# A change to a kernel

A Trainium2 kernel in raw Bass. Each change is traced through the code before it is run; then its result is given, and at the end why.

## The inputs

From the reference program:

~~~python
D_MODEL = 1024
BATCH = 1
SEQ = 256
DEPTH = 2
HEAD_DIM = 64
N_ATTN_HEADS = 8
N_KV_HEADS = 2
GQA_GROUP = N_ATTN_HEADS // N_KV_HEADS
ATTN_WIDTH = N_ATTN_HEADS * HEAD_DIM
KV_WIDTH = N_KV_HEADS * HEAD_DIM
ROPE_DIM = HEAD_DIM // 4
ROPE_THETA = 500000.0
DILATED_PATTERNS = ((128, 1), (512, 4), (2048, 16))
ATTN_BLOCK = 128
SSM_HEAD_DIM = 64
SSM_HEADS = 16
SSM_INNER = SSM_HEADS * SSM_HEAD_DIM
SSM_GROUPS = 2
D_STATE = 128
CONV_WIDTH = 4
CHUNK = 128
CONV_CH = SSM_INNER + 2 * SSM_GROUPS * D_STATE
MIX_WIDTH = ATTN_WIDTH + SSM_INNER
Q_END = ATTN_WIDTH
K_END = Q_END + KV_WIDTH
V_END = K_END + KV_WIDTH
Z_END = V_END + SSM_INNER
XBC_END = Z_END + CONV_CH
IN_PROJ = XBC_END + SSM_HEADS
FFN_HIDDEN = ((8 * D_MODEL + 3 * 256 - 1) // (3 * 256)) * 256
EPS = 1e-5
DEPTH_2 = 4
N_HEADS = D_MODEL // HEAD_DIM
D_FF = 2816
NORM_EPS = 1e-6
N_MIXERS = 3
REL_BUCKETS = 32
REL_MAX_DIST = 1024
QBLK = 128
A_KV_HEADS = 2
A_WINDOW = 128
B_KV_GROUPS = 4
CMP_LEN = 32
def setup_inputs(seed=0):
    out = dict(first_inputs(seed))
    for name, value in second_inputs(seed + 1).items():
        if name != "x":
            out[name + "_2"] = value
    return out
def setup_inputs(seed=0):
    import zlib
    import numpy as np
    out = dict(_drawn_inputs(seed))
    spreads = {}
    factors = {}
    for name, (base, spread) in spreads.items():
        noise = np.random.default_rng([zlib.crc32(name.encode()), seed]).standard_normal(out[name].shape)
        drawn = base * np.exp(spread * noise) if base else spread * noise
        out[name] = __import__('jax').numpy.asarray(drawn.astype(out[name].dtype))
    for name, factor in factors.items():
        out[name] = (out[name] * factor).astype(out[name].dtype)
    return out
~~~

## The kernel

This version passes the check below. Parts that the changes do not touch are left out, as marked.

~~~python
import math
from contextlib import ExitStack
import numpy as np
import concourse.bass as bass
from concourse import mybir
F32 = mybir.dt.float32
F32R = mybir.dt.float32r
I32 = mybir.dt.int32
ALU = mybir.AluOpType
ACT = mybir.ActivationFunctionType
AX_X = mybir.AxisListType.X
P = 128
SEQ = 256
NT = SEQ // P
D = 1024
KT = D // P
# ... lines 17 to 121 left out
def build_block(nc, T, out, stages):
    a = b = units = pairs = proj = gains = dups = outs = pre = post = 0
    for k, s in enumerate(stages):
        s.k = k
        s.a0, s.b0, s.unit0, s.pair0, s.proj0 = a, b, units, pairs, proj
        s.gain0, s.dup0, s.out0, s.pre, s.post = gains, dups, outs, pre, post
        outs += s.kind != "final"
        pre += s.kind != "final"
# ... lines 130 to 142 left out
    with ctx:
# ... lines 144 to 149 left out
        xT_hi, xT_lo = sb("xT_hi", [P, KT, SEQ], F32R), sb("xT_lo", [P, KT, SEQ], F32R)
# ... lines 151 to 246 left out
        acc = ctx.enter_context(nc.psum_tensor("acc", [P, 4, 512], F32))
# ... lines 248 to 261 left out
        turned, turn_hi, turn_lo = sem("turned"), sem("turn_hi"), sem("turn_lo")
# ... lines 263 to 327 left out
        def hi_slot_a(act, n, width=256, par=None):
# ... lines 329 to 332 left out
            nc.scalar.activation(a_view(hi_a, par)[:, :, 0:width], a_view(raw_a, par)[:, :, 0:width],
                                 ACT.Copy).then_inc(a_hi, 1)
# ... lines 335 to 339 left out
            par = n % 2 if par is None else par
            dve.wait_ge(a_hi, n + 1)
            nc.vector.tensor_tensor(a_view(lo_a, par)[:, :, 0:width], a_view(raw_a, par)[:, :, 0:width],
                                    a_view(hi_a, par)[:, :, 0:width].bitcast(F32), ALU.subtract).then_inc(a_lo, 1)
        def hi_slot_b(act, m, par):
            act.wait_ge(b_full[par], fills(m, par, 16))
            if not isinstance(m, int) or m >= 2:
                act.wait_ge(b_used, m - 1)
            nc.scalar.activation(hi_b[:, par, :], raw_b[:, par, :], ACT.Copy).then_inc(b_hi, 1)
        def lo_slot_b(dve, m, par):
            dve.wait_ge(b_hi, m + 1)
            nc.vector.tensor_tensor(lo_b[:, par, :], raw_b[:, par, :], hi_b[:, par, :].bitcast(F32),
                                    ALU.subtract).then_inc(b_lo, 1)
        def ahead_a(split, eng, n):
            s, i = stage_slot(n)
            if s is not None:
                split(eng, n, 256 if s.kind == "ffn" else slot_words(s, i))
        turn_bank = acc[:, :, :].rearrange("p (t h) (k c) -> p t h k c", t=NT, k=4)
        turn_others = [gu[:, 0, :], gu[:, 1, :], tp[:, 0, :], tp[:, 1, :]]
        def turn_y_pe(pe, L):
            for tt in range(NT):
                pe.wait_ge(yn_ready, 2 * L + tt + 1)
                for kt in range(KT):
                    mm = nc.tensor.transpose(turn_others[kt // 2][:, (kt % 2) * 256 + tt * P:(kt % 2) * 256 + (tt + 1) * P],
                                             y[:, tt, kt * P:(kt + 1) * P], ident)
                    if tt and kt % 2:
                        mm.then_inc(yturned, 1)
        def turn_y_act(act, L, col):
            for q in range(4):
                act.wait_ge(yturned, 4 * L + q + 1)
                for e in range(2):
                    kt = 2 * q + e
                    ins = nc.scalar.activation(oT_hi[:, 4 + kt, :], turn_others[q][:, e * 256:(e + 1) * 256],
                                               ACT.Copy, scale=col(kt))
                ins.then_inc(yturn_hi, 1)
        def turn_y_dve(dve, L, col):
            for q in range(4):
                dve.wait_ge(yturn_hi, 4 * L + q + 1)
                for e in range(2):
                    kt = 2 * q + e
                    ins = nc.vector.scalar_tensor_tensor(oT_lo[:, 4 + kt, :], turn_others[q][:, e * 256:(e + 1) * 256],
                                                         col(kt), oT_hi[:, 4 + kt, :].bitcast(F32), ALU.mult, ALU.subtract)
                ins.then_inc(yturn_lo, 1)
        def col(k, r):
            return cols[:, k, r:r + 1]
        def pre_col(s):
            if s.kind == "hybrid":
                return lambda kt: col(1, 8 * s.layer + kt)
            if s.kind == "ffn" and s.block == 1:
                return lambda kt: col(1, 16 + 8 * s.layer + kt)
            which = 2 if s.kind != "ffn" else 4 * s.half
            r = (s.layer % 2) * 48 + which * 8
            return lambda kt: col(2 + s.layer // 2, r + kt)
        def eps_of(s):
            return EPS1 if s.kind == "hybrid" or (s.kind == "ffn" and s.block == 1) or s.kind == "final" else EPS2
        def post_gain(s):
            return T["norm_g_2"][s.layer, 3 if s.kind != "ffn" else 1 + 4 * s.half]
        def wait_x(eng, s, t, h):
            if s.k:
                eng.wait_ge(x_ready[t], 2 * (s.k - 1) + h + 1)
            elif t == 0 and h == 0:
                eng.wait_ge(loaded, 16 * LOADS)
                eng.wait_ge(setup_dve, 1)
        def keep_warm(n):
            for _ in range(n):
                nc.tensor.matmul(tp[:, 0, 0:P], ident, C("flip"), start=True, stop=True)
        def pre_pe(pe, s):
            for t in range(NT):
                for h in range(2):
                    wait_x(pe, s, t, h)
                    if s.k == 0 and t == 0 and h == 0:
                        pe.wait_ge(bias_row_ready, 1)
                    for kt in range(4 * h, 4 * h + 4):
                        mm = nc.tensor.transpose(turn_bank[:, t, h, kt % 4, :], x[:, t, kt * P:(kt + 1) * P], ident)
                    mm.then_inc(turned, 1)
        def pre_act(act, s):
            col = pre_col(s)
            for t in range(NT):
                for h in range(2):
                    act.wait_ge(turned, 4 * s.pre + 2 * t + h + 1)
# ... lines 420 to 428 stand in the diff
        def square_x(act, s, t):
            wait_x(act, s, t, 1)
            act.drain()
            nc.scalar.activation(junk, x[:, t, :], ACT.Square, scale=D ** -0.5, accum_out=ssx[:, t:t + 1]).then_inc(sq_act, 1)
        def by_t(v):
            return v.rearrange("p (t c) -> p t c", t=NT)
        def rows_act(act, s):
            act.wait_ge(rb_ps, s.pre + 1)
            nc.scalar.activation(rb, tp[:, 1, 0:256], ACT.Copy).then_inc(rb_ready, 1)
# ... lines 438 to 444 stand in the diff
                ins.then_inc(turn_lo, 1)
            dve.wait_ge(rstdx_ready, 2 * s.pre + 2)
            if s.kind == "B":
                nc.vector.tensor_scalar(nrstdx, rstdx, -1.0, None, ALU.mult)
            for t in range(NT):
                ins = nc.vector.tensor_scalar(diag[:, t, :], ident, rstdx[:, t:t + 1], None, ALU.mult)
            ins.then_inc(diag_ready, 1)
            if s.kind == "ffn":
                lo_slot_b(dve, s.b0, 0)
            ahead_a(lo_slot_a, dve, s.a0 + 1)
        def rows_pe(pe, s):
            pe.wait_ge(diag_ready, s.pre + 1)
            for t in range(NT):
                mm = nc.tensor.matmul(tp[:, 1, t * P:(t + 1) * P], ones, diag[:, t, :], start=True, stop=True)
            mm.then_inc(rb_ps, 1)
        def added_norm(s):
            return not (s.kind == "hybrid" or (s.kind == "ffn" and s.block == 1))
        def wait_out(eng, s, t, c):
            if 2 * t + c < 3:
                eng.wait_ge(out_done, 3 * s.out0 + 2 * t + c + 1)
            elif s.kind == "ffn":
                eng.wait_ge(b_used, s.b0 + FT)
            else:
                eng.wait_ge(a_used, s.a0 + KINDS[s.kind][1])
        def post_act(act, s):
            if not added_norm(s):
                return
            scale = D ** -0.5 * (2 if s.kind == "ffn" else 1)
            for t in range(NT):
                for c in range(2):
                    wait_out(act, s, t, c)
                    nc.scalar.activation(junk[:, c * 512:(c + 1) * 512], acc[:, 2 * t + c, :], ACT.Square, scale=scale,
                                         accum_out=ssy[:, 2 * t + c:2 * t + c + 1]).then_inc(post_sq, 1)
                act.drain()
        def post_dve(dve, s):
            def half(v, t, c):
                return v[:, t, c * 512:(c + 1) * 512]
            if not added_norm(s):
                for t in range(NT):
                    for c in range(2):
                        wait_out(dve, s, t, c)
                        if s.kind == "ffn":
                            ins = nc.vector.scalar_tensor_tensor(half(x, t, c), acc[:, 2 * t + c, :], rstdx[:, t:t + 1], half(x, t, c),
                                                                 ALU.mult, ALU.add)
                        else:
                            ins = nc.vector.tensor_tensor(half(x, t, c), acc[:, 2 * t + c, :], half(x, t, c), ALU.add)
                        ins.then_inc(x_ready[t], 1)
                return
            e = 4 * s.post
            dve.wait_ge(gain_full, 16 * (s.gain0 + 1))
            for t in range(NT):
                dve.wait_ge(post_sq, e + 2 * t + 1)
                nc.vector.tensor_tensor(half(xn, t, 0), acc[:, 2 * t, :], gain_b[:, 0:512], ALU.mult)
                dve.wait_ge(post_sq, e + 2 * t + 2)
                nc.vector.tensor_tensor(half(xn, t, 1), acc[:, 2 * t + 1, :], gain_b[:, 512:1024], ALU.mult)
                dve.wait_ge(rstdy_ready, 2 * s.post + t + 1)
                dve.drain()
                for c in range(2):
                    nc.vector.scalar_tensor_tensor(half(x, t, c), half(xn, t, c), rstdy[:, t:t + 1], half(x, t, c),
                                                   ALU.mult, ALU.add).then_inc(x_ready[t], 1)
# ... lines 505 to 515 stand in the diff
                                                  start=(part == 0 and e == 0 and kt == 0), stop=(part == 2 and e == 1 and kt == KT - 1))
            return mm
        def ffn_in_pe(pe, s, n, m, pa, pm, first=False):
            pe.wait_ge(a_hi, n + 1)
            if not isinstance(m, int) or m >= 2:
                pe.wait_ge(hid_ready, m - 1)
            w_hi, w_lo = a_view(hi_a, pa), a_view(lo_a, pa)
# ... lines 523 to 528 stand in the diff
                for kt in range(KT):
                    w = w_hi[:, kt, e * P:(e + 1) * P]
                    nc.tensor.matmul(o, w, xT_hi[:, kt, :], start=(kt == 0), stop=False)
                    nc.tensor.matmul(o, w, xT_lo[:, kt, :], start=False, stop=False)
                if e == 0:
                    pe.wait_ge(a_lo, n + 1)
                for kt in range(KT):
                    mm = nc.tensor.matmul(o, w_lo[:, kt, e * P:(e + 1) * P], xT_hi[:, kt, :], start=False, stop=(kt == KT - 1))
            mm.then_inc(a_used, 1)
        def down_pe(lhs_hi, lhs_lo, w_hi, w_lo, start, stop):
            for t in range(NT):
                for c in range(2):
                    for i, (l, w) in enumerate(((lhs_hi, w_hi), (lhs_hi, w_lo), (lhs_lo, w_hi))):
                        mm = nc.tensor.matmul(acc[:, 2 * t + c, :], l[:, t * P:(t + 1) * P], w[:, c * 512:(c + 1) * 512],
                                              start=(start and i == 0), stop=(stop and i == 2))
                    if stop and 2 * t + c < 3:
                        mm.then_inc(out_done, 1)
            return mm
        def ffn_out_pe(pe, m, pm, start=False, stop=False):
            pe.wait_ge(hid_lo, m + 1)
            pe.wait_ge(b_lo, m + 1)
            down_pe(h_hi[:, pm, :], h_lo[:, pm, :], hi_b[:, pm, :], lo_b[:, pm, :], start, stop).then_inc(b_used, 1)
        def ffn_pe(pe, s):
            pre_pe(pe, s)
            ffn_in_pe(pe, s, s.a0, s.b0, s.a0 % 2, 0, first=True)
            ffn_in_pe(pe, s, s.a0 + 1, s.b0 + 1, (s.a0 + 1) % 2, 1)
            ffn_out_pe(pe, s.b0, 0, start=True)
            with pe.Fori(1, FT // 2 - 1) as i:
                for e in range(2):
                    ffn_in_pe(pe, s, 2 * i + (s.a0 + e), 2 * i + (s.b0 + e), (s.a0 + e) % 2, e)
                    ffn_out_pe(pe, 2 * i + (s.b0 + e - 1), 1 - e)
            ffn_in_pe(pe, s, s.a0 + FT - 2, s.b0 + FT - 2, s.a0 % 2, 0)
            ffn_out_pe(pe, s.b0 + FT - 3, 1)
            ffn_in_pe(pe, s, s.a0 + FT - 1, s.b0 + FT - 1, (s.a0 + 1) % 2, 1)
            ffn_last_pe(pe, s)
        def ffn_last_pe(pe, s):
            def bank_pe(pm, t, c, stop):
                w = slice(c * 512, (c + 1) * 512)
                for i, (l, r) in enumerate(((h_hi, hi_b), (h_hi, lo_b), (h_lo, hi_b))):
                    mm = nc.tensor.matmul(acc[:, 2 * t + c, :], l[:, pm, t * P:(t + 1) * P], r[:, pm, w],
                                          start=False, stop=(stop and i == 2))
                return mm
            m = s.b0 + FT - 2
            pe.wait_ge(hid_lo, m + 1)
            pe.wait_ge(b_lo, m + 1)
            for t, c in ((0, 0), (0, 1), (1, 0)):
                bank_pe(0, t, c, False)
            pe.wait_ge(hid_lo, m + 2)
            pe.wait_ge(b_lo, m + 2)
            for c in range(2):
                bank_pe(1, 0, c, True).then_inc(out_done, 1)
            bank_pe(0, 1, 1, False).then_inc(b_used, 1)
            bank_pe(1, 1, 0, True).then_inc(out_done, 1)
            bank_pe(1, 1, 1, True).then_inc(b_used, 1)
        def ffn_tile_act(act, n, m, pa, pm, more_a, more_b):
            act.wait_ge(hid_scaled, m + 1)
            if not isinstance(m, int) or m >= 2:
                act.wait_ge(hid_ready, m - 1)
            nc.scalar.activation(sg[:, pm, :], gs[:, pm, :], ACT.Silu).then_inc(hid_gate, 1)
            act.wait_ge(hid_ready, m + 1)
            if not isinstance(m, int) or m >= 2:
                act.wait_ge(b_used, m - 1)
            nc.scalar.activation(h_hi[:, pm, :], hh32[:, pm, :], ACT.Copy).then_inc(hid_hi, 1)
            if more_a:
                hi_slot_a(act, n + 2, par=pa)
            if more_b:
                hi_slot_b(act, m + 1, 1 - pm)
        def ffn_tile_dve(dve, n, m, pa, pm, more_a, more_b):
            dve.wait_ge(a_used, n + 1)
            nc.vector.tensor_tensor(gs[:, pm, :], gu[:, pm, 0:256], rb, ALU.mult).then_inc(hid_scaled, 1)
            dve.wait_ge(hid_gate, m + 1)
            if not isinstance(m, int) or m >= 2:
                dve.wait_ge(hid_lo, m - 1)
                dve.wait_ge(hid_hi, m - 1)
            nc.vector.tensor_tensor(hh32[:, pm, :], sg[:, pm, :], gu[:, pm, 256:512], ALU.mult).then_inc(hid_ready, 1)
            dve.wait_ge(hid_hi, m + 1)
            nc.vector.tensor_tensor(h_lo[:, pm, :], hh32[:, pm, :], h_hi[:, pm, :].bitcast(F32), ALU.subtract)\
                .then_inc(hid_lo, 1)
            if more_a and more_b:
                lo_slot_a(dve, n + 2, par=pa)
            if more_b:
                lo_slot_b(dve, m + 1, 1 - pm)
        def ffn_tiles(eng, s, tile):
            def pair(i, more_a, end):
                for e in range(2):
                    tile(eng, 2 * i + (s.a0 + e), 2 * i + (s.b0 + e), (s.a0 + e) % 2, e, more_a, not (end and e))
            pair(0, True, False)
            with eng.Fori(1, FT // 2 - 1) as i:
                pair(i, True, False)
            pair(FT // 2 - 1, s.a0 + FT < A_TOTAL, True)
        def ffn_act(act, s):
            pre_act(act, s)
            hi_slot_b(act, s.b0, 0)
            rows_act(act, s)
            ffn_tiles(act, s, ffn_tile_act)
            post_act(act, s)
        def ffn_dve(dve, s):
            pre_dve(dve, s)
            dve.wait_ge(rb_ready, s.pre + 1)
            ffn_tiles(dve, s, ffn_tile_dve)
            post_dve(dve, s)
        def ffn_sync(sp, s):
            if s.block == 1:
                gate, up, down = T["w_gate"][s.layer], T["w_up"][s.layer], T["w_down"][s.layer]
                up0 = 0
            else:
                gate = up = T["ffn_w_in_2"][s.layer, s.half]
                down, up0 = T["ffn_w_out_2"][s.layer, s.half], FF
            gate = gate.rearrange("(k p) n -> p k n", p=P)
            up = up.rearrange("(k p) n -> p k n", p=P)
            def tile(n, m, j, pa, pm):
                dst = a_view(raw_a, pa)
                if not isinstance(n, int) or n >= 2:
                    sp.wait_ge(a_lo, n - 1)
                sp.dma_start(dst[:, :, 0:P], gate[:, :, bass.ds(j * P, P)]).then_inc(a_full[pa], 16)
                sp.dma_start(dst[:, :, P:2 * P], up[:, :, bass.ds(j * P + up0, P)]).then_inc(a_full[pa], 16)
                if not isinstance(m, int) or m >= 2:
                    sp.wait_ge(b_lo, m - 1)
                sp.dma_start(raw_b[:, pm, :], down[bass.ds(j * P, P), :]).then_inc(b_full[pm], 16)
            for e in range(2):
                tile(s.a0 + e, s.b0 + e, e, (s.a0 + e) % 2, e)
            with sp.Fori(1, FT // 2) as i:
                for e in range(2):
                    tile(2 * i + (s.a0 + e), 2 * i + (s.b0 + e), 2 * i + e, (s.a0 + e) % 2, e)
            if s.block == 2:
                load_gain(sp, s, post_gain(s))
        def load_gain(sp, s, row):
            for t in range(NT):
                sp.wait_ge(x_ready[t], 2 * (s.k - 1 if s.kind == "final" else s.k))
            sp.dma_start(gain_b, row.partition_broadcast(P)).then_inc(gain_full, 16)
        def mixer_sync(sp, s):
            if s.kind == "B":
                for m in range(2):
                    for c in (0, HD):
                        sp.dma_start(w2dup[:, m, :, c:c + HD], T["b_cmp_w2_2"][0, m].rearrange("(e p) d -> p e d", p=P))\
                            .then_inc(w2_full, 16)
            for i in range(KINDS[s.kind][1]):
                n = s.a0 + i
                if n >= 2:
                    sp.wait_ge(a_lo, n - 1)
                for k0, width, src in slot_sources(s, i):
                    sp.dma_start(a_view(raw_a, n)[:, k0:k0 + 4, 0:width], src).then_inc(a_full[n % 2], 16)
            if s.kind != "hybrid":
                load_gain(sp, s, post_gain(s))
        def proj_modes(s):
            return {"hybrid": [{"q": "f", "kv": "m", "xbc": "f"}.get(kind, "t") for kind, _ in HY_SLOTS], "A": "fmfff",
                    "B": "ffff" + "ff" + "f" + "t" + "f" + "t" + "t", "C": "fft" * 4}[s.kind]
        def proj_pe(pe, s, i):
            n, p, mode, width = s.a0 + i, s.proj0 + i, proj_modes(s)[i], slot_words(s, i)
            bank = gu[:, p % 2, :]
            w_hi, w_lo = a_view(hi_a, n), a_view(lo_a, n)
            jobs = []
            if mode == "f":
                jobs = [("f", e * 256, e * P, P) for e in range(2)]
            elif mode == "m":
                jobs = [("f", 0, 0, P)] + [("t", 256 + t * P, P, P, t) for t in range(NT)]
            else:
                jobs = [("t", t * 256, 0, width, t) for t in range(NT)]
            pe.wait_ge(a_lo, n + 1)
            if p >= 2:
# ... lines 689 to 694 stand in the diff
                for kt in range(KT):
                    wh, wl = w_hi[:, kt, c0:c0 + w], w_lo[:, kt, c0:c0 + w]
                    first, last = kt == 0, kt == KT - 1
                    if job[0] == "f":
                        o = bank[:, o0:o0 + 256]
                        nc.tensor.matmul(o, wh, xT_hi[:, kt, :], start=first, stop=False)
                        nc.tensor.matmul(o, wh, xT_lo[:, kt, :], start=False, stop=False)
                        mm = nc.tensor.matmul(o, wl, xT_hi[:, kt, :], start=False, stop=last)
                    else:
                        o, t = bank[:, o0:o0 + w], job[4]
                        xh, xl = xT_hi[:, kt, t * P:(t + 1) * P], xT_lo[:, kt, t * P:(t + 1) * P]
                        nc.tensor.matmul(o, xh, wh, start=first, stop=False)
                        nc.tensor.matmul(o, xh, wl, start=False, stop=False)
                        mm = nc.tensor.matmul(o, xl, wh, start=False, stop=last)
            mm.then_inc(a_used, 1)
        def proj_done(eng, p):
            eng.wait_ge(proj_out[p % 2], p // 2 + 1)
        def evacuate(eng, s, i, copy):
            n, p = s.a0 + i, s.proj0 + i
            eng.wait_ge(a_used, n + 1)
            copy(gu[:, p % 2, :]).then_inc(proj_out[p % 2], 1)
        def scaled(out, bank, rows=slice(0, P)):
            n = out.shape[1]
            return nc.vector.tensor_tensor(out, bank.rearrange("p (u t) -> p u t", u=n),
                                           rb[rows, :].unsqueeze(1).broadcast_to([out.shape[0], n, SEQ]), ALU.mult)
        def by_token(out, bank, func=ACT.Copy, factor=None):
            for t in range(NT):
                ins = nc.scalar.activation(out[:, t, :], bank[:, t, :], func, scale=(rstdx if factor is None else factor)[:, t:t + 1])
            return ins
        def out_pe(pe, s, slots):
            n_out = OUT_SLOTS[s.kind]
            first = s.a0 + KINDS[s.kind][1] - n_out
            for r in slots:
                n = first + r
                if s.kind == "hybrid" and r >= 2:
                    pe.wait_ge(yturn_lo, 4 * s.layer + r - 1)
                else:
                    pe.wait_ge(o_lo, s.pair0 + 2 * r + 2)
                pe.wait_ge(a_lo, n + 1)
                if r == n_out - 1:
                    last_out_pe(s, n, r).then_inc(a_used, 1)
                    continue
                for e in range(2):
                    k = 2 * r + e
                    mm = down_pe(oT_hi[:, k, :], oT_lo[:, k, :], hi_a[:, n % 2, e * D:(e + 1) * D],
                                 lo_a[:, n % 2, e * D:(e + 1) * D], k == 0, False)
                mm.then_inc(a_used, 1)
        def last_out_pe(s, n, r):
            for t in range(NT):
                for c in range(2):
                    for e in range(2):
                        k = 2 * r + e
                        l_hi, l_lo = oT_hi[:, k, t * P:(t + 1) * P], oT_lo[:, k, t * P:(t + 1) * P]
                        w = slice(e * D + c * 512, e * D + (c + 1) * 512)
                        w_hi, w_lo = hi_a[:, n % 2, w], lo_a[:, n % 2, w]
                        for i, (l, w) in enumerate(((l_hi, w_hi), (l_hi, w_lo), (l_lo, w_hi))):
                            mm = nc.tensor.matmul(acc[:, 2 * t + c, :], l, w, start=False, stop=(e == 1 and i == 2))
                    if 2 * t + c < 3:
                        mm.then_inc(out_done, 1)
            return mm
        def out_split(split, eng, s, slots=None):
            n_out = OUT_SLOTS[s.kind]
            first = s.a0 + KINDS[s.kind][1] - n_out
            for r in slots or range(0 if s.kind == "hybrid" else 2, n_out):
                if split is lo_slot_a and r == n_out - 1:
                    continue
                ahead_a(split, eng, first + r + 2)
        def unit(s, w):
            if s.kind == "hybrid":
                g = 2 * w // (H1 // KV1)
                return w, 0, kT1[:, g, :], (v1, g * HD, g * HD), C("dilated").unsqueeze(1).broadcast_to([P, 2, 384])
            if s.kind == "A":
                g = 2 * w // 8
                return w, 0, kT2[:, g, :], (v2, g * HD, g * HD), bias[:, 2 * w:2 * w + 2, :]
            if s.kind == "B":
                u, br = w // 2, w % 2
                g = 2 * u // 4
                return u, br, kT2[:, 4 * br + g, :], (v2b, 256 * br + g * HD, 256 * br + g * HD), bias[:, 2 * u:2 * u + 2, :]
            return w, 0, kT2[:, w, :], (v2, 2 * w * HD, (2 * w + 1) * HD), bias[:, 2 * w:2 * w + 2, :]
        def branches(s):
# ... lines 775 to 857 left out
        def attention_act(act, s, steps):
            W, nb = n_units(s), branches(s)
            for k in steps:
                if 0 <= k - 2 < W:
                    g = s.unit0 + k - 2
                    act.wait_ge(pt_ready, 2 * split_units(s, k - 2) - 1)
                    nc.scalar.activation(probT[:, g % 2, 0:512], gu[:, 0, :], ACT.Copy).then_inc(pt_act, 1)
# ... lines 865 to 878 left out
                if 0 <= k - 2 < W and (k - 2) % nb == nb - 1:
# ... lines 880 to 882 left out
                    nc.scalar.activation(oT_hi[:, u, :], tp[:, o % 2, 0:256], ACT.Copy).then_inc(o_hi, 1)
# ... lines 884 to 1067 left out
        def woven_proj_pe(pe, s, i):
# ... lines 1069 to 1073 left out
            for e in range(2):
                o, half = bank[:, e * 256:e * 256 + width], slice(e * P, (e + 1) * P)
                for kt in range(KT):
# ... lines 1077 to 1079 left out
                    if mode == "f":
                        wh, wl = w_hi[:, kt, half], w_lo[:, kt, half]
                        nc.tensor.matmul(o, wh, xT_hi[:, kt, :], start=first, stop=False)
                        nc.tensor.matmul(o, wh, xT_lo[:, kt, :], start=False, stop=False)
                        mm = nc.tensor.matmul(o, wl, xT_hi[:, kt, :], start=False, stop=last)
                    else:
                        xh, xl = xT_hi[:, kt, half], xT_lo[:, kt, half]
# ... lines 1087 to 1154 left out
        def turned_act(act, s, w):
            g = s.unit0 + w
            act.wait_ge(pt_whole, woven_units(s, w))
            nc.scalar.activation(probT[:, g % 2, :], turn_flat, ACT.Copy).then_inc(pt_act, 1)
        def values_act(act, s, w):
            act.wait_ge(o_ready, s.pair0 + w + 1)
            nc.scalar.activation(oT_hi[:, w, :], tp[:, 1, 256:512], ACT.Copy).then_inc(o_hi, 1)
# ... lines 1162 to 1176 left out
        def ac_dve(dve, s):
# ... lines 1178 to 1180 left out
            dve.wait_ge(rb_ready, s.pre + 1)
# ... lines 1182 to 1288 left out
        def b_act(act, s):
            pre_act(act, s)
            rows_act(act, s)
            for i in range(11):
# ... lines 1293 to 1300 left out
                if i in (3, 5):
                    m = (i - 3) // 2
                    act.wait_ge(z_ready, m + 1)
                    nc.scalar.activation(oT_hi[:, 4 * m:4 * m + 4, :], zpos[m].rearrange("p (k t) -> p k t", k=4), ACT.Copy)\
# ... lines 1305 to 1316 left out
            nc.scalar.activation(hid2, acc[:, 0, 0:P], ACT.Copy).then_inc(hid_out, 1)
            act.wait_ge(cmp_kv, 1)
            for h in range(2):
                r = slice(64 * h, 64 * h + 64)
                ins = nc.scalar.activation(kcd[r, :, h, :], gu[r, 0, 0:64].rearrange("p (g n) -> p g n", g=BG), ACT.Copy)
            ins.then_inc(ckv_out, 1)
            act.wait_ge(cmp_kv, 2)
            nc.scalar.activation(vcb, gu[:, 1, 0:256].rearrange("p (g n) -> p g n", g=BG), ACT.Copy).then_inc(ckv_out, 1)
# ... lines 1325 to 1327 left out
            for q in range(2):
                act.wait_ge(cmp_pt, q + 1)
                nc.scalar.activation(pcT[:, 2 * q:2 * q + 2, :], tp[:, q, :].rearrange("p (g t) -> p g t", g=2),
                                     ACT.Copy).then_inc(cmp_pt_out, 1)
# ... lines 1332 to 1334 left out
        def b_dve(dve, s):
            pre_dve(dve, s)
            nc.vector.memset(kcd, 0.0)
            dve.wait_ge(rb_ready, s.pre + 1)
# ... lines 1339 to 1515 left out
        def hybrid_act(act, s):
# ... lines 1517 to 1519 left out
            for i in range(1, KINDS[s.kind][1]):
                for h in range(2):
# ... lines 1522 to 1549 left out
                    if p == 21:
                        act.wait_ge(bc_ps, L + 1)
                        nc.scalar.activation(btok, acc[:, 2, 0:256].rearrange("p (g n) -> p g n", g=2), ACT.Copy)
                        nc.scalar.activation(cbT, acc[:, 3, :].rearrange("p (c g l) -> p c g l", c=2, g=2), ACT.Copy).then_inc(bc_out, 1)
                        silu_act(act, s, 5)
                    if p == 25:
                        act.wait_ge(state_ps, L + 1)
                        nc.scalar.activation(st0, tp[:, :, :].rearrange("p g n -> p (g n)"), ACT.Copy).then_inc(state_out, 1)
# ... lines 1558 to 1573 left out
        def tap_act(act, s, i, r):
            proj_done(act, s.proj0 + i)
            for e in range(2):
                k = 2 * r + e
                ins = nc.scalar.activation(conv[:, k, :], upad[:, e, 3:259], ACT.Identity,
                                           bias=col(0, 96 + CT * s.layer + k), scale=col(0, 4 * CT * s.layer + 3 * CT + k))
# ... lines 1580 to 1595 left out
        def ssm_col(s):
            return lambda kt: col(1, 32 + 8 * s.layer + kt)
        def hybrid_dve(dve, s):
# ... lines 1599 to 1601 left out
            dve.wait_ge(rb_ready, s.pre + 1)
# ... lines 1603 to 1688 left out
        def taps_dve(dve, s, i):
            L = s.layer
            dve.wait_ge(tap3, 6 * L + (i - 4) % 6 + 1)
            for tap in range(3):
                for e in range(2):
                    k = 2 * i + e
                    ins = nc.vector.scalar_tensor_tensor(conv[:, k, :], upad[:, e, tap:tap + 256],
                                                         col(0, 4 * CT * L + CT * tap + k), conv[:, k, :],
# ... lines 1697 to 1771 left out
        def pre_pool(pool, s):
            for t in range(NT):
                pool.wait_ge(sq_act, 2 * s.pre + t + 1)
# ... lines 1775 to 1801 left out
        def final_act(act, s):
            for t in range(NT):
                wait_x(act, s, t, 1)
                act.drain()
                nc.scalar.activation(junk, x[:, t, :], ACT.Square, scale=D ** -0.5, accum_out=ssx[:, t:t + 1]).then_inc(final_sq, 1)
            for b in range(4, 8):
                act.wait_ge(flip_ready, b + 1)
                flip_out(lambda o, i: nc.scalar.activation(o, i, ACT.Copy), b).then_inc(flip_act, 1)
# ... lines 1810 to 1845 left out
        def setup_dve_(dve):
# ... lines 1847 to 1864 left out
            for part in two_pi:
                nc.vector.scalar_tensor_tensor(arg, turns_, -part, arg, ALU.mult, ALU.add)
# ... lines 1867 to 1946 left out
~~~

## The check

Each version is built for the chip and then run in the instruction-level simulator with its race detector on. The run must end, and the outputs must be finite and agree with the reference within bounds. A version can fail by a data race, a semaphore race, a deadlock, NaN or inf, wrong values, a read of memory that it has not written, or a refusal by the build. The simulator fills memory that was never written with NaN and refuses most reads of bytes that still belong to an earlier tile.

## Change 1, to the kernel above

~~~diff
--- before.py
+++ after.py
@@ -420,9 +420,9 @@
                     if t == 0 and h == 0 and s.k == 0:
                         wait_x(act, s, 0, 0)
                     for kt in range(4 * h, 4 * h + 4):
-                        ins = nc.scalar.activation(xT_hi[:, kt, t * P:(t + 1) * P], turn_bank[:, t, h, kt % 4, :],
-                                                   ACT.Copy, scale=col(kt))
-                    ins.then_inc(turn_hi, 1)
+                        nc.scalar.activation(xT_hi[:, kt, t * P:(t + 1) * P], turn_bank[:, t, h, kt % 4, :],
+                                             ACT.Copy, scale=col(kt)).then_inc(turn_hi, 1)
+            for t in range(NT):
                 square_x(act, s, t)
             if s.k and stages[s.k - 1].kind in ("A", "C", "hybrid"):
                 ahead_a(hi_slot_a, act, s.a0 + 1)
@@ -438,7 +438,7 @@
         def pre_dve(dve, s):
             col = pre_col(s)
             for h in range(2):
-                dve.wait_ge(turn_hi, 4 * s.pre + 2 + h + 1)
+                dve.wait_ge(turn_hi, 16 * s.pre + 8 + 4 * h + 4)
                 for kt in range(4 * h, 4 * h + 4):
                     ins = nc.vector.scalar_tensor_tensor(by_t(xT_lo[:, kt, :]), turn_bank[:, :, h, kt % 4, :],
                                                          col(kt), by_t(xT_hi[:, kt, :].bitcast(F32)), ALU.mult, ALU.subtract)
@@ -505,11 +505,11 @@
         def first_products(pe, s, bank, w_hi, w_lo):
             for part in range(3):
                 for q in range(2):
-                    if part == 2 and q == 1:
-                        rows_pe(pe, s)
-                    if part != 1:
-                        pe.wait_ge((turn_hi, None, turn_lo)[part], (4 * s.pre + 2 + q + 1, None, 2 * s.pre + q + 1)[part])
+                    if part == 2:
+                        pe.wait_ge(turn_lo, 2 * s.pre + q + 1)
                     for kt in range(4 * q, 4 * q + 4):
+                        if part == 0:
+                            pe.wait_ge(turn_hi, 16 * s.pre + 8 + kt + 1)
                         for e in range(2):
                             w = (w_lo if part == 1 else w_hi)[:, kt, e * P:(e + 1) * P]
                             mm = nc.tensor.matmul(bank[:, e * 256:(e + 1) * 256], w, (xT_lo if part == 2 else xT_hi)[:, kt, :],
@@ -523,6 +523,7 @@
             if first:
                 pe.wait_ge(a_lo, n + 1)
                 first_products(pe, s, gu[:, pm, :], w_hi, w_lo).then_inc(a_used, 1)
+                rows_pe(pe, s)
                 return
             for e in range(2):
                 o = gu[:, pm, e * 256:(e + 1) * 256]
@@ -689,6 +690,7 @@
                 proj_done(pe, p - 2)
             if i == 0:
                 first_products(pe, s, bank, w_hi, w_lo).then_inc(a_used, 1)
+                rows_pe(pe, s)
                 return
             for job in jobs:
                 o0, c0, w = job[1:4]
~~~

### Trace

1. The diff, hunk by hunk.
 - `pre_act`: `turn_hi` goes from one increment per (t, h) to one per (t, h, kt). Both `square_x` calls move behind all copies from `turn_bank` (four `acc` banks) into `xT_hi`.
 - `pre_dve`: the `turn_hi` threshold becomes `16 * s.pre + 8 + 4 * h + 4`.
 - `first_products`: `rows_pe` leaves part 2, the part 0 wait moves inside the kt loop, and the part 2 wait on `turn_lo` keeps its value.
 - `ffn_in_pe`, `proj_pe`: `rows_pe(pe, s)` is called after `first_products(...).then_inc(a_used, 1)`. It touches `diag_ready`, `rb_ps` and `tp[:, 1, 0:256]`.

2. `turn_hi` counts. The loops are t, then h, then kt over four. With `s.pre` = 0, t=0 gives 1..4 for kt 0..3 and 5..8 for kt 4..7; t=1 gives 9..12 and 13..16. A stage therefore adds 16. At `s.pre` = 1 the first increment is 17, at `s.pre` = 7 it is 113. No printed line other than these copies increments `turn_hi`, and every increment comes from one queue, which the Trainium skill's PSUM page calls strict FIFO for ScalarE. No different set of increments can meet a threshold.

3. DVE threshold. For `s.pre` = 0, h=0 waits 12 and h=1 waits 16. DVE h=0 reads `turn_bank[:, :, 0, ...]`, which is `acc` banks 0 and 2, and `xT_hi[:, 0..3, :]`. At 12 ACT has finished t=0 entirely and t=1, h=0, so both token halves of kt 0..3 are written. Can ACT collide on a bank? ACT's remaining copies read t=1, h=1, which is bank 3. DVE h=1 reads banks 1 and 3 only after 16. For `s.pre` = 7 the values are 124 and 128, against a stage range of 113..128. The banks stay disjoint.

4. PE threshold. Part 0 at kt waits `16 * s.pre + 8 + kt + 1`: kt=0 waits 9, kt=3 waits 12, kt=7 waits 16. The moving operand `xT_hi[:, kt, :]` spans 256 tokens. Increment 9+kt is the t=1 copy of that kt, and the t=0 copy was increment kt+1, so both halves are present. Part 1 reads `xT_hi` at all kt after part 0 has passed 16. Part 2 reads `xT_lo` after `turn_lo` 2*pre+1 and 2*pre+2, whose increments on DVE are untouched.

5. Accumulation flags. `start` is still only at part 0, e 0, kt 0, and `stop` at part 2, e 1, kt 7. The removed `rows_pe` wrote `tp` bank 1 in the middle of the `gu` group; now it writes after the group. Neither order shares a bank with `gu`, and the returned `mm` carrying `a_used` is the same last product.

6. Does a later `rows_pe` make a wait cycle? PE finishes `first_products` on `a_lo`, `turn_hi`, `turn_lo` and, in projections, `proj_done(pe, p - 2)`. None of those needs `rb_ps` of this stage: `turn_lo` comes in `pre_dve` before its `rstdx_ready` wait. Then `rows_pe` waits `diag_ready`, which needs `rstdx_ready`, fed from `sq_act` through the pool. `square_x` waits only on `x_ready` and drains, after copies that need `turned`, which `pre_pe` posts ahead of `first_products`. ACT reaches `rows_act` after `pre_act` and, in an ffn, `hi_slot_b`, which asks for a load and older `b_used`. DVE waits `rb_ready` only after posting `diag_ready`. The chain runs one way.

7. Second slot. In `pre_dve`, `ahead_a(lo_slot_a, dve, s.a0 + 1)` waits on `a_hi`. In the printed lines its producer is `ahead_a(hi_slot_a, ...)` in `pre_act`, for previous A, C or hybrid stages, or the preceding ffn's `hi_slot_a(act, n + 2)`. In that tail n+2 reaches `a0 + FT` and `a0 + FT + 1`, the next stage's first two slots. None of these producers waits for `rows_pe` of the new stage.

8. Formerly `a_used` for slot `a0` implied that PE had passed `diag_ready`, hence `rstdx` was ready. Which reader lost that? DVE waits `rb_ready` before its ffn tiles, and in `ac_dve`, `b_dve` and `hybrid_dve`. `ffn_act` and `b_act` call `rows_act` before later work, which passes through `rb_ps`. So a reader of `rb` or `rstdx` on these paths still has its own edge. The heads of `hybrid_act` and the A/C ACT routine are left out.

9. `tp` bank 1 and `diag` reuse. `rows_pe` runs later, so could a following access overlap it? The next PE work after an ffn's first tile is `ffn_in_pe` on `gu` bank 1, then `ffn_out_pe` on `acc`; `keep_warm` uses `tp` bank 0. `rows_act` reads `tp[:, 1, 0:256]` after `rb_ps`. The next stage's write of `diag` by DVE follows this stage's `rb_ready`, which follows `rb_ps`. The matmul therefore finished reading `diag`.

10. `acc` reuse after the transposes. The first later product into `acc` follows `first_products` on PE, which waits `turn_lo` 2*pre+2. That increment follows the last DVE read of `turn_bank`, and DVE itself waited for all 16 ACT reads. Banks 0..3 are free by then.

11. `square_x` moved. It reads `x[:, t, :]` and writes `junk` and `ssx`. Each call still has `act.drain()` before it, which separates the two `junk` writes. The post update of `x` on DVE follows `rstdx_ready`, after `sq_act`. The pool still sees t=0 then t=1 through `2 * s.pre + t + 1`.

12. Left-out callers. An unprinted wait on `turn_hi` with the old scale, or an unprinted call of `first_products`, would break; none appears in the printed lines, where both uses of `first_products` gained a `rows_pe`.

13. Weighing. Counts, thresholds and bank use agree for first, middle and last kt, and no cycle appears. The riskiest new access is PE's kt-by-kt read of `xT_hi`, closed by `pe.wait_ge(turn_hi, 16 * s.pre + 8 + kt + 1)`. The forecast is a pass, with the residue in the left-out lines.

Verdict before the run: it passes the check (chance of passing: 90 in 100).

### Result

The version passed the check. It also gave the right result on a Trainium2 chip.

## Why change 1 passed

A near version failed with a data race:

~~~text
PsumBankConflict: PSUM bank conflict (core 0): DVE READ(acc) and the earlier Activation READ(acc) both use PSUM bank 2, partitions 0-31, and nothing orders them: the earlier instruction is Activation instruction #17 and engine DVE is only synchronized with Activation instructions through #14.
Prior Instruction I-1505 : ACT Activation out=[dt.float32r@xT_hi_set+896:[[2048, 128], [1, 128]]] in=[dt.float32@acc_set+1408:[[2048, 128], [1, 128]], 0, dt.float32@cols_set+131:[[512, 128], [1, 1]], 0] func=ActivationFunctionType.Copy  update:S[turn_hi]++1
[cut]
~~~

From that version to this one:

~~~diff
--- before.py
+++ after.py
@@ -439,6 +439,6 @@
             col = pre_col(s)
             for h in range(2):
+                dve.wait_ge(turn_hi, 16 * s.pre + 8 + 4 * h + 4)
                 for kt in range(4 * h, 4 * h + 4):
-                    dve.wait_ge(turn_hi, 16 * s.pre + 8 + kt + 1)
                     ins = nc.vector.scalar_tensor_tensor(by_t(xT_lo[:, kt, :]), turn_bank[:, :, h, kt % 4, :],
                                                          col(kt), by_t(xT_hi[:, kt, :].bitcast(F32)), ALU.mult, ALU.subtract)
~~~

The weak spot is DVE reading `turn_bank` while ACT still copies from it. `turn_bank` puts (t, h) in `acc` bank 2t+h, so one DVE instruction for h=0 reads banks 0 and 2, whichever kt it takes. The Trainium skill says two engines on one bank and quadrant collide, two reads included, so the wait must cover the whole bank, not the kt block.

`dve.wait_ge(turn_hi, 16 * s.pre + 8 + 4 * h + 4)` does that. At `s.pre` = 0 it waits 12 for h=0, when ACT has finished all four copies from bank 2 and only bank 3 remains. For h=1 it waits 16, when ACT has finished its `turn_bank` copies.

The near version waited `16 * s.pre + 8 + kt + 1`, 9 at kt=0. DVE could then read bank 2 while ACT copied kt 1 to 3 from it. The message names that bank: ACT's `acc_set+1408` is bank 2, block 3, and `xT_hi_set+896` is kt 3, t=1. DVE was synchronized through #14, likely the kt 0 copy, and #17 was kt 3. The data it needed were already written; only the bank was shared.

PE may keep per-kt waits because it reads `xT_hi` in SBUF, and its products write `gu`.

The trace in hindsight. The forecast was right. Step 3 decided it: thresholds 12 and 16 were set against the banks ACT still reads, and bank 3 was the only one left at 12. No step that carries the verdict is false. Step 1 is loose: only the t=0 `square_x` call moves past copies, since the t=1 call already came after all of them. Step 6 leaves two waits of `ffn_in_pe` out of its list, `a_hi` and, from the second ffn on, `hid_ready` at m - 1; the first comes before `a_lo` and the second belongs to an earlier ffn, so no cycle arises. Step 13 called PE's read of `xT_hi` the riskiest access; the near failure shows the DVE read of `acc` was the tighter one, though step 3 had closed it. Steps 7, 8 and 12 leaned partly on left-out lines: other producers of `a_hi`, the heads of `hybrid_act` and the A/C ACT routine, and unseen waits on `turn_hi`. The passing run settles these for the inputs tested.

To carry over. When a semaphore is made to count smaller pieces, check each consumer of PSUM by bank and quadrant: it may start only when the other engine has finished with every bank it touches in the same quadrant, even if its own piece is ready and both engines only read.
